# A change to a kernel

A Trainium2 kernel in Tile. Each change is traced through the code before it is run; then its result is given, and at the end why.

## The inputs

From the reference program:

~~~python
D_MODEL = 1024
BATCH = 1
SEQ = 512
DEPTH = 2
DEC_BATCH = 8
DEC_SEQ = 1
PAST_LEN = 1024
PAGE_SIZE = 128
N_MIXERS = 2
N_ATTN_LAYERS = (DEPTH + 1) // 2
N_SSM_LAYERS = DEPTH // 2
ATTN_GROUPS = ((128, 1), (512, 4), (2048, 16))
N_ATTN_GROUPS = len(ATTN_GROUPS)
ATTN_HEADS = 16
HEAD_DIM = D_MODEL // ATTN_HEADS
ATTN_WIDTH = ATTN_HEADS * HEAD_DIM
ATTN_IN_WIDTH = N_ATTN_GROUPS * 3 * ATTN_WIDTH
ROPE_THETA = 10000.0
SCALE = HEAD_DIM ** -0.5
D_INNER = 2 * D_MODEL
SSM_HEAD_DIM = 64
SSM_HEADS = D_INNER // SSM_HEAD_DIM
SSM_GROUPS = 8
HEADS_PER_GROUP = SSM_HEADS // SSM_GROUPS
D_STATE = 128
CONV_K = 4
CONV_DIM = D_INNER + 2 * SSM_GROUPS * D_STATE
SSM_IN_WIDTH = D_INNER + CONV_DIM + SSM_HEADS
SSD_CHUNK = 128
D_FF = 4 * D_MODEL
ALPHA = (2 * DEPTH) ** 0.25
BETA = (8 * DEPTH) ** -0.25
LN_EPS = 1e-5
RMS_EPS = 1e-5
kernel_name = 'hybrid_dilated_attn_ssd_decoder_step'
F32 = jnp.float32
~~~

The reference program's inputs, by name, type and shape:

~~~text
x_prompt: float32 [1, 512, 1024]
x_sample: float32 [8, 1, 1024]
cache_kv_w128: float32 [1, 8, 128, 2, 16, 64]
cache_kv_w512: float32 [1, 8, 512, 2, 16, 64]
cache_kv_w2048: float32 [1, 8, 1024, 2, 16, 64]
state_ssm: float32 [1, 8, 32, 64, 128]
state_conv: float32 [1, 8, 3, 4096]
attn_w_in: float32 [1, 1024, 9216]
attn_w_out: float32 [1, 1024, 1024]
ssm_w_in: float32 [1, 1024, 6176]
ssm_conv_w: float32 [1, 4, 4096]
ssm_conv_b: float32 [1, 4096]
ssm_dt_bias: float32 [1, 32]
ssm_a_log: float32 [1, 32]
ssm_d: float32 [1, 32]
ssm_norm_w: float32 [1, 2048]
ssm_w_out: float32 [1, 2048, 1024]
mlp_w1: float32 [2, 1024, 4096]
mlp_w2: float32 [2, 4096, 1024]
ln_mix_g: float32 [2, 1024]
ln_mix_b: float32 [2, 1024]
ln_ffn_g: float32 [2, 1024]
ln_ffn_b: float32 [2, 1024]
~~~

## The kernel

This version passes the check below. Parts that the changes do not touch are left out, as marked.

~~~python
import math
from contextlib import ExitStack
import concourse.bass as bass
import concourse.tile as tile
from concourse import mybir
from concourse._compat import with_exitstack
F32 = mybir.dt.float32
F32R = mybir.dt.float32r
I32 = mybir.dt.int32
AF = mybir.ActivationFunctionType
ALU = mybir.AluOpType
AX = mybir.AxisListType
PSUM = bass.MemoryType.PSUM
DRAM = bass.MemoryType.DRAM
P = 128
D = 1024
KD = D // P
SEQ = 512
NB = 8
NT = SEQ + NB
HALF = NT // 2
PAST = 1024
NH = 16
E = 64
SCALE = E ** -0.5
ALPHA = 4 ** 0.25
EPS = 1e-5
NEG = -1.0e30
C_ID, C_U, C_M0, C_M2, C_SEL, C_HM, C_COS, C_SIN, C_END = 0, 128, 256, 512, 640, 768, 770, 770 + NT, 770 + 2 * NT
NDB, NSB, NVB = 3, 3, 2
NU = 46
UW = 2 * NT
WRAW = 4
def cols(part):
    return part if isinstance(part, slice) else slice(part * HALF, (part + 1) * HALF)
class Lane:
    def __init__(self):
        self.todo = []
        self.cur = None
    def add(self, gen):
        self.todo.append(gen)
    def step(self, first):
        if self.cur is None:
            if first or not self.todo:
                return
            self.cur = self.todo.pop(0)
        try:
            next(self.cur)
        except StopIteration:
            self.cur = None
    @property
    def busy(self):
        return self.cur is not None or bool(self.todo)
class Slice:
    def __init__(self, srcs, kind="std", shape=None, uses=2):
        self.srcs, self.kind, self.shape, self.uses = srcs, kind, shape or (KD, P), uses
        self.raw, self.out = [], []
        self.loaded = self.done = self.last_use = None
class Net:
    def __init__(self, ctx, tc, ins, outs):
        self.ctx, self.tc, self.nc = ctx, tc, tc.nc
        self.I, self.O = ins, outs
        pool = lambda **kw: ctx.enter_context(tc.tile_pool(bufs=1, **kw))
# ... lines 64 to 81 left out
    def unit(self, name, dtype=F32):
        return self.up.tile([P, UW], dtype, name=name, tag="U", bufs=NU)
    def pair(self, name, dtype=F32):
        t = self.unit(name, dtype)
        return t[:, 0:NT], t[:, NT:UW]
    def lane(self, name):
        return self.lanes.setdefault(name, Lane())
    def after(self, n, fn):
        self.n_timers += 1
        self.timers.append((self.now + n, self.n_timers, fn))
    def run_lanes(self, timers):
        if timers:
            due = sorted(t for t in self.timers if t[0] <= self.now)
            self.timers = [t for t in self.timers if t[0] > self.now]
            for _, _, fn in due:
                fn()
        for lane in list(self.lanes.values()):
            lane.step(timers)
    def slot(self, work, evac):
        out = work() if work else None
        self.run_lanes(True)
        self.feed()
        if evac:
            evac(out)
        self.run_lanes(False)
        self.now += 1
    @property
    def pending(self):
        return bool(self.timers) or any(x.busy for x in self.lanes.values())
    def drain(self):
        while self.pending:
            self.slot(None, None)
    def feed(self, first=False):
        if self.half_split:
            self.split_lo()
        if self.n_split < len(self.slices):
# ... lines 118 to 120 left out
            used = sum(len(x.out) for x in self.w_live)
            if s.loaded is not None and (s.loaded < self.now or first) and used + need <= self.wbuf:
                self.split_hi(s)
                self.w_live.append(s)
                self.n_split += 1
        while self.n_load < len(self.slices):
            s = self.slices[self.n_load]
            self.raw_live = [x for x in self.raw_live if x.done is None or x.done >= self.now and not first]
            if sum(len(x.srcs) for x in self.raw_live) + len(s.srcs) > WRAW:
                break
            for src in s.srcs:
                t = self.unit("wraw")[:, 0:D]
                self.nc.sync.dma_start(out=t.rearrange("p (a b) -> p a b", a=s.shape[0]), in_=src)
                s.raw.append(t)
            s.loaded = self.now
            self.raw_live.append(s)
            self.n_load += 1
            if self.n_load > 8 and self.n_load % self.copy_every == 0:
                self.copy_some(1)
    def split_hi(self, s):
        nc = self.nc
        for _ in range(2 if s.kind == "qk" else 1):
            s.out.append((self.unit("whi", F32R)[:, 0:D], self.unit("wlo", F32R)[:, 0:D]))
        todo = []
        if s.kind == "qk":
            for ab in range(2):
                hi, lo = s.out[ab]
                for i, raw in enumerate(s.raw):
                    src = raw.rearrange("p (k h a e) -> p k h a e", k=KD, h=2, a=2)[:, :, :, ab, :]
                    dh = hi.rearrange("p (k i h e) -> p k i h e", k=KD, i=2, h=2)[:, :, i]
                    dl = lo.rearrange("p (k i h e) -> p k i h e", k=KD, i=2, h=2)[:, :, i]
                    nc.scalar.activation(out=dh, in_=src, func=AF.Copy)
                    todo.append((dl, src, dh))
        else:
            hi, lo = s.out[0]
            nc.scalar.activation(out=hi, in_=s.raw[0], func=AF.Copy)
            todo.append((lo, s.raw[0], hi))
        self.half_split = (s, todo)
    def split_lo(self):
        s, todo = self.half_split
        for lo, src, hi in todo:
            self.nc.vector.tensor_tensor(out=lo, in0=src, in1=hi.bitcast(F32), op=ALU.subtract)
        s.done = self.now
        self.half_split = None
    def weights(self, s, i=0, m=0, width=P):
        while s.done is None:
            self.feed(True)
        s.last_use = self.now
        s.uses -= 1
        hi, lo = s.out[i]
        return [(hi[:, at:at + P], lo[:, at:at + P]) for at in range(m * P, D, width)]
    def plan_copies(self):
        for src, dst, first, n in (
            (self.I["cache_kv_w2048"], self.O[9], 0, PAST),
            (self.I["cache_kv_w512"], self.O[8], 1, 511),
            (self.I["cache_kv_w128"], self.O[7], 1, 127),
        ):
            s = src[0].rearrange("b t k h e -> b t (k h e)")
            d = dst[0].rearrange("b t k h e -> b t (k h e)")
            step = 128
            for b in range(NB):
# ... lines 182 to 185 left out
    def copy_some(self, n):
        for _ in range(n):
            if self.copies:
                d, s = self.copies.pop()
                self.nc.sync.dma_start(out=d, in_=s)
    def split(self, hi, lo, src):
        self.nc.scalar.activation(out=hi, in_=src, func=AF.Copy)
        self.nc.vector.tensor_tensor(out=lo, in0=src, in1=hi.bitcast(F32), op=ALU.subtract)
    def bank(self, tag, name, bufs):
        return self.ps.tile([P, 512], F32, name=name, tag=tag, bufs=bufs)
    def dense(self, w, x, half):
        cs = cols(half)
        tag = self.dense_banks[self.n_dense % len(self.dense_banks)]
        self.n_dense += 1
        out = self.bank(tag, "psd", NDB if tag == "D" else NVB)[:, 0:cs.stop - cs.start]
        n = 0
        for (wh, wl), (xh, xl) in zip(w, x):
            for a, b in ((wh, xh), (wh, xl), (wl, xh)):
                self.nc.tensor.matmul(out, a, b[:, cs], start=n == 0, stop=n == 3 * len(w) - 1)
                n += 1
        return out
    def evac(self, out, in_):
        self.evac_turn += 1
        if self.evac_turn % 2:
            self.nc.scalar.activation(out=out, in_=in_, func=AF.Copy)
        else:
            self.nc.vector.tensor_copy(out, in_)
    def setup(self):
        nc = self.nc
        self.cb = self.cp.tile([P, C_COS], F32, name="cb")
        trig = self.unit("trig")
        self.ident = self.cb[:, C_ID:C_ID + P]
        self.upper = self.cb[:, C_U:C_U + P]
        self.m0 = self.cb[:, C_M0:C_M0 + 256]
        self.m2 = self.cb[:, C_M2:C_M2 + P]
        self.cossin = trig.rearrange("p (a t) -> p a t", a=2)
        self.sel = self.cb[0:2, C_SEL:C_SEL + P]
        self.hmask = self.cb[:, C_HM:C_HM + 2]
        nc.sync.dma_start(out=self.ident, in_=self.I["consts"][:, C_ID:C_ID + P])
        self.trig = trig
        self.ones_d = self.cp.tile([P, P], F32, name="ones_d")
        nc.vector.memset(self.ones_d, 1.0 / D)
        self.ones1 = self.cp.tile([P, 1], F32, name="ones1")
        nc.vector.memset(self.ones1, 1.0)
        self.mhalf = self.cp.tile([P, 8], F32, name="mhalf")
        nc.vector.memset(self.mhalf, -0.5)
        self.lng = self.cp.tile([P, 8, KD], F32, name="lng")
    def norm_params(self):
        nc = self.nc
        t = self.unit("lnrows")[0:8, 0:D]
        for i, nm in enumerate(("ln_mix_g", "ln_mix_b", "ln_ffn_g", "ln_ffn_b")):
            nc.sync.dma_start(out=t[2 * i:2 * i + 2], in_=self.I[nm])
        for _ in range(6):
            yield
        b = self.bank("S", "lnT", NSB)
        for k in range(KD):
            nc.tensor.transpose(b[:, k * 8:(k + 1) * 8], t[:, k * P:(k + 1) * P], self.ident[0:8, 0:8])
        yield
        nc.vector.tensor_copy(self.lng, b[:, 0:64].rearrange("p (k r) -> p r k", k=KD))
        yield
    def load_x(self):
        nc = self.nc
        x = [self.pair("x", F32R) for _ in range(KD)]
        toks = [self.unit("xtok")[:, 0:D] for _ in range(4)]
        ts = self.unit("xtoks")[0:NB, 0:D]
        def load(i):
            nc.sync.dma_start(out=toks[i], in_=self.I["x_prompt"][0, i * P:(i + 1) * P, :])
        for i in range(3):
            load(i)
        self.feed(True)
        load(3)
        nc.sync.dma_start(out=ts, in_=self.I["x_sample"].rearrange("b o d -> (b o) d"))
# ... lines 258 to 266 left out
        def rest():
            for kk in range(0, KD, 4):
                b = self.bank("S", "xT", NSB)
                for k in range(4):
                    nc.tensor.transpose(b[:, k * P:(k + 1) * P], toks[3][:, (kk + k) * P:(kk + k + 1) * P], self.ident)
                for k in range(4):
                    self.split(x[kk + k][0][:, c:SEQ], x[kk + k][1][:, c:SEQ], b[:, k * P:(k + 1) * P])
            b = self.bank("S", "xTs", NSB)
            for k in range(KD):
                nc.tensor.transpose(b[:, k * NB:(k + 1) * NB], ts[:, k * P:(k + 1) * P], self.ident[0:NB, 0:NB])
            for k in range(KD):
                self.split(x[k][0][:, SEQ:NT], x[k][1][:, SEQ:NT], b[:, k * NB:(k + 1) * NB])
        self.after(0, rest)
        return x
    def token_sums(self, bank, at, src, ones, n):
        for i in range(0, n, P):
            t0 = min(i, n - P)
            self.nc.tensor.matmul(bank[:, at + i // P:at + i // P + 1], src[:, t0:t0 + P], ones, start=True, stop=True)
    def rstd(self, name, bank, at, n):
        nb = -(-n // P)
        v = self.sp.tile([P, 2, 5], F32, name=name, tag=name, bufs=2)
        self.nc.scalar.activation(out=v[:, 0, 0:nb], in_=bank[:, at:at + nb], func=AF.Copy)
        self.nc.gpsimd.tensor_tensor(out=v[:, 1, 0:nb], in0=v[:, 0, 0:nb], in1=self.mhalf[:, 0:nb], op=ALU.pow)
        return v[:, 1]
    def to_rows(self, bank, v, i, t0, n):
        self.nc.tensor.matmul(bank[:, t0:t0 + n], v[:, i:i + 1].broadcast_to((P, P)), self.ident[:, P - n:P], start=True, stop=True)
    def norm(self, acc, total, x, which, layer, half):
        nc = self.nc
        cs = slice(half * HALF, (half + 1) * HALF)
        bank = self.bank("S", "ln", NSB)
        row = bank[:, 0:HALF]
        yield
        nc.tensor.matmul(row, self.ones_d, total, start=True, stop=True)
# ... lines 300 to 310 left out
        for _ in range(3):
# ... lines 312 to 315 left out
        for _ in range(3 if which == layer == half == 0 else 1):
# ... lines 317 to 351 left out
    def attn_layer(self, plan):
# ... lines 353 to 360 left out
        def part(k):
            parts[k] = self.pair("opart", F32R)
            self.split(parts[k][0], parts[k][1], o[k])
        def residual(m):
            if m % 2 == 0:
                acc.extend(self.pair("acc"))
            nc.vector.tensor_tensor(out=acc[m], in0=x[m][0].bitcast(F32), in1=x[m][1].bitcast(F32), op=ALU.add)
# ... lines 368 to 386 left out
        self.copy_every = 2
        def out_slot(ks, m, half, evac):
            def work():
                w = []
                for i in ks:
                    w += self.weights(sl_out[i][m // 4], m=m % 4, width=512)
                return self.dense(w, [parts[k] for i in ks for k in (2 * i, 2 * i + 1)], half)
            self.slot(work, evac)
# ... lines 395 to 406 left out
    def add_to(self, acc, m, half, alpha=None, total=None):
        nc = self.nc
        cs = cols(half)
        def f(ps):
            a = acc[m][:, cs]
            if alpha:
                nc.vector.scalar_tensor_tensor(out=a, in0=a, scalar=alpha, in1=ps, op0=ALU.mult, op1=ALU.add)
            else:
                nc.vector.tensor_tensor(out=a, in0=a, in1=ps, op=ALU.add)
            if total is not None:
                if m == 1:
                    nc.vector.tensor_tensor(out=total, in0=acc[0][:, cs], in1=a, op=ALU.add)
                elif m > 1:
                    nc.vector.tensor_tensor(out=total, in0=total, in1=a, op=ALU.add)
        return f
    def finish_sublayer(self, last, acc, which, layer):
        x = [self.pair("x", F32R) for _ in range(KD)]
        self.dense_banks = "DDDVV"
        tot = self.unit("ln_tot")
        self.wbuf = max(self.wbuf, 10)
        for half in range(2):
            total = tot[:, half * HALF:(half + 1) * HALF]
            for m in range(KD):
                last(m, half, self.add_to(acc, m, half, total=total))
            self.lane("N").add(self.norm(acc, total, x, which, layer, half))
        return x
    def mlp_plan(self, layer):
        w1 = self.I["mlp_w1"][layer].rearrange("(k p) (q m f) -> p k q m f", p=P, q=4, m=KD)
        w2 = self.I["mlp_w2"][layer].rearrange("(q k p) (m f) -> p q k m f", p=P, q=4, m=KD)
        sl1, sl2 = [], []
        for q in range(4):
            sl1.append([Slice([w1[:, :, q, m]]) for m in range(KD)])
            sl2.append([Slice([w2[:, q, :, m]]) for m in range(KD)])
            self.slices += sl1[-1] + sl2[-1]
        return sl1, sl2
    def mlp(self, plan, x, acc):
# ... lines 443 to 446 left out
        for q in range(4):
            h = [self.pair("hid", F32R) for _ in range(KD)]
            def hidden(m, half):
                cs = slice(half * HALF, (half + 1) * HALF)
                def f(ps):
                    t = self.unit("relu")[:, 0:2 * HALF].rearrange("p (i t) -> p i t", i=2)
                    nc.scalar.activation(out=t[:, 0], in_=ps, func=AF.Relu)
                    nc.scalar.activation(out=t[:, 1], in_=t[:, 0], func=AF.Square)
                    def hi():
                        nc.scalar.activation(out=h[m][0][:, cs], in_=t[:, 1], func=AF.Copy)
                    def lo():
                        nc.vector.tensor_tensor(out=h[m][1][:, cs], in0=t[:, 1], in1=h[m][0][:, cs].bitcast(F32), op=ALU.subtract)
                    if q == 3 and m == KD - 1 and half:
                        hi()
                        lo()
                    else:
                        self.after(1, hi)
                        self.after(1 if m == KD - 1 else 2, lo)
                return f
            order = [(m, half) for half in range(2) for m in range(KD)] if q == 0 else [(m, half) for m in range(KD) for half in range(2)]
# ... lines 467 to 474 left out
    def project_qk(self, g, x, cur, sqk):
        nc = self.nc
        F1, F2 = self.pair("F")
        if g != 1:
            cur["K2"] = list(self.pair("K"))
        K = cur["K2"].pop(0)
        cur["F1"][g], cur["F2"][g] = F1, K
        m = {}
        def rope_a(half):
            def f(p1):
                c0 = half * HALF
                m[half] = self.unit("ropem").rearrange("p (i t) -> p i t", i=4)
                nc.vector.tensor_tensor(out=m[half][:, 0:2], in0=p1.unsqueeze(1).broadcast_to((P, 2, HALF)),
                                        in1=self.cossin[:, :, c0:c0 + HALF], op=ALU.mult)
            return f
        def rope_b(half):
            def f(p2):
                c0 = half * HALF
                cs = slice(c0, c0 + HALF)
                t = m[half]
                nc.vector.tensor_tensor(out=t[:, 2:4], in0=p2.unsqueeze(1).broadcast_to((P, 2, HALF)),
                                        in1=self.cossin[:, :, cs], op=ALU.mult)
                nc.vector.tensor_tensor(out=F1[:, cs], in0=t[:, 0], in1=t[:, 3], op=ALU.subtract)
                nc.vector.tensor_tensor(out=F2[:, cs], in0=t[:, 2], in1=t[:, 1], op=ALU.add)
                if half:
                    self.after(1, gather)
                    self.after(2, heads)
            return f
        def gather():
            lo, hi = slice(0, 64), slice(64, P)
            nc.scalar.activation(out=K[lo], in_=F1[hi], func=AF.Copy)
            nc.scalar.activation(out=K[hi], in_=F2[hi], func=AF.Copy)
            nc.scalar.activation(out=F1[hi], in_=F2[lo], func=AF.Copy)
        def heads():
            kz = self.unit("Kz")[:, 0:2 * SEQ].rearrange("p (h t) -> p h t", h=2)
            src = K[:, 0:SEQ] if g == 0 else K[:, 0:SEQ].rearrange("p (m r) -> p r m", r=4)
            for h in range(2):
                dst = kz[:, h] if g == 0 else kz[:, h].rearrange("p (r m) -> p r m", r=4)
                nc.scalar.activation(out=dst, in_=src, func=AF.Copy, scale=self.hmask[:, h:h + 1])
            cur["Kz"][g] = kz
        for half in range(2):
            self.slot(lambda: self.dense(self.weights(sqk, 0), x, half), rope_a(half))
            self.slot(lambda: self.dense(self.weights(sqk, 1), x, half), rope_b(half))
    def project_v(self, g, x, cur, sv):
        if g != 1:
            cur["V2"] = list(self.pair("V"))
        V = cur["V"][g] = cur["V2"].pop(0)
        def keep_v(half):
            def f(pv):
                self.nc.scalar.activation(out=V[:, half * HALF:(half + 1) * HALF], in_=pv, func=AF.Copy)
            return f
        for half in range(2):
            self.slot(lambda: self.dense(self.weights(sv), x, half), keep_v(half))
    def blocks(self, t, g):
        if g == 0:
            return [t[:, i * P:(i + 1) * P] for i in range(4)]
        return [t[:, r:SEQ:4] for r in range(4)]
    NK = (P, P, 67)
    CACHE = (("cache_kv_w128", 1, P), ("cache_kv_w512", 4, P), ("cache_kv_w2048", 16, 64))
    def load_cache(self, c, g, kv, cur):
        nm, step, n = self.CACHE[g]
        src = self.I[nm][0].rearrange("b t k (c h) e -> t b k c (h e)", h=2)
        src = src[0:(n - 1) * step + 1:step, :, :, c, :]
        t = self.unit("cache")[:, 0:D].rearrange("p (b f) -> p b f", b=NB)
        self.nc.sync.dma_start(out=t[0:n], in_=src[:, :, kv, :])
        cur["cv" if kv else "ck"][g] = t
    def new_rows(self, c, g, cur, bank, at, ts):
        nc = self.nc
        n = len(ts)
        rows = self.sp.tile([NB, 3, P], F32, name="newrows", tag="newrows", bufs=2)[:, 0:n]
        nc.scalar.activation(out=rows, in_=bank[0:NB, 0:n * P].rearrange("p (t f) -> p t f", t=n), func=AF.Copy)
        ks = self.O[7 + g][0].rearrange("b t k (c h) e -> b t k c (h e)", h=2)
        def store():
            nc.sync.dma_start(out=cur["scr"][at:at + n, g].rearrange("t b f -> b t f"), in_=rows)
            i = max(at, 1)
            nc.sync.dma_start(out=ks[:, ks.shape[1] - 1, i - 1:at + n - 1, c, :], in_=rows[:, i - at:])
            cur["stored"].add((g, at + n))
        self.after(1, store)
    def attn_values(self, c, g, cur, late=True):
        nc = self.nc
        V = cur["V"][g]
        vb = self.blocks(V, g)
        if g != 1:
            cur["Vt2"] = list(self.pair("Vt"))
        Vt = cur["Vt2"].pop(0)[:, 0:SEQ].rearrange("p (i f) -> p i f", i=4)
        out = self.O[2 + g][0, 0].rearrange("t k (c h) e -> t k c (h e)", h=2)[:, :, c, :]
        b = self.bank("S", "vT", NSB)
        for i in range(4):
            nc.tensor.transpose(b[:, i * P:(i + 1) * P], vb[i], self.ident)
        if late:
            bn = self.bank("S", "nT", NSB)
            nc.tensor.transpose(bn[0:NB, 0:P], V[:, SEQ:NT], self.ident)
        yield
        nc.scalar.activation(out=Vt.rearrange("p i f -> p (i f)"), in_=b, func=AF.Copy)
        cur["Vt"][g] = Vt
        if late:
            self.new_rows(c, g, cur, bn, 2, [V])
        def store():
            if g == 0:
                nc.sync.dma_start(out=out[:, 1, :], in_=Vt[:, 3, :])
            else:
                nc.sync.dma_start(out=out.rearrange("(m r) k f -> m r k f", r=4)[:, :, 1, :], in_=Vt)
        self.after(1, store)
        yield
    def attn_scores(self, c, g, cur, o, late):
        nc = self.nc
        F1, F2 = cur["F1"][g], cur["F2"][g]
        kb = self.blocks(F2, g)
        out = self.O[2 + g][0, 0].rearrange("t k (c h) e -> t k c (h e)", h=2)[:, :, c, :]
        self.load_cache(c, g, 0, cur)
        if not late:
            yield from self.attn_values(c, g, cur, False)
        if late:
            yield
            yield
        bk = self.bank("S", "kT", NSB)
        natural = lambda t: t.rearrange("p (h a e) -> p a h e", h=2, a=2)
        ident = self.ident.rearrange("p (a h e) -> p a h e", a=2, h=2)
        for i in ((3,) if g == 0 else range(4)):
            nc.tensor.transpose(natural(bk[:, i * P:(i + 1) * P]), kb[i], ident)
        ts = [F1, F2] if late else [F1, F2, cur["V"][g]]
        bn = self.bank("S", "nT", NSB)
        for i, t in enumerate(ts):
            row = bn[0:NB, i * P:(i + 1) * P]
            if i < 2:
                nc.tensor.transpose(natural(row), t[:, SEQ:NT], ident)
            else:
                nc.tensor.transpose(row, t[:, SEQ:NT], self.ident)
        yield
        if g == 0:
            cur["scr"] = self.dp.tile([3, 3, NB, P], F32, name="newscr", tag="newscr", bufs=2)
            cur["ss"] = self.sp.tile([P, 3, 16], F32, name="ss", tag="ss", bufs=2)
            cur["st"] = self.sp.tile([P, 2, 4, 2, 3, 2], F32, name="st", tag="st", bufs=2)
        scr, ss = cur["scr"], cur["ss"]
        self.new_rows(c, g, cur, bn, 0, ts)
        if g != 1:
            cur["Kt2"] = list(self.pair("Kt"))
        Kt = cur["Kt2"].pop(0)[:, 0:SEQ].rearrange("p (i f) -> p i f", i=4)
        if g == 0:
            nc.vector.tensor_copy(Kt[:, 3, :], bk[:, 3 * P:4 * P])
        else:
            nc.vector.tensor_copy(Kt.rearrange("p i f -> p (i f)"), bk)
        def store():
            if g == 0:
                nc.sync.dma_start(out=out[:, 0, :], in_=Kt[:, 3, :])
            else:
                nc.sync.dma_start(out=out.rearrange("(m r) k f -> m r k f", r=4)[:, :, 0, :], in_=Kt)
        nk = self.NK[g]
        old = 64 if g == 2 else P
        def spread():
            if g == 2:
                nc.sync.dma_start(out=cur["ck"][2][64:nk], in_=scr[1])
            cur["qb"] = self.unit("qb")[:, 0:D].rearrange("p (b f) -> p b f", b=NB)
            nc.sync.dma_start(out=cur["qb"][0:old], in_=scr[0, g].unsqueeze(0).broadcast_to((old, NB, P)))
            if g == 2:
                nc.sync.dma_start(out=cur["qb"][64:nk], in_=scr[0])
        def prod():
            q = cur["qb"]
            nc.vector.tensor_tensor(out=q[0:nk], in0=q[0:nk], in1=cur["ck"][g][0:nk], op=ALU.mult)
            cur["qp", g] = q
        def total():
            nc.vector.tensor_reduce(out=ss[0:nk, g, :], in_=cur["qp", g][0:nk].rearrange("p b (h e) -> p (b h) e", h=2), axis=AX.X, op=ALU.add)
        self.after(1, store)
        self.after(3, spread)
        self.after(5, prod)
        self.after(6, total)
        if g == 2:
            for i, d in ((0, 4), (1, 6), (2, 7)):
                self.after(d, lambda i=i: self.load_cache(c, i, 1, cur))
            self.after(7, lambda: self.lane("C").add(self.attn_sample(c, cur, o)))
        yield
        st = cur["st"]
        neg = self.sp.tile([P, 2, 4], F32, name="neg", tag="neg", bufs=2)
        kz = cur["Kz"][g]
        both = lambda t: t.rearrange("p (h k) -> p h k", h=2)
        pts = []
        for js in ((0,), (1,), (2,), (3,)) if g == 0 else ((0, 1), (2, 3)):
            if not pts:
                pts = list(self.pair("prob"))
            pt = pts.pop(0)
            b = self.bank("S", "s", NSB)
            tiles, q0 = [], 0
            for j in js:
                if g == 0:
                    n = P if j == 0 else 2 * P
                    k0 = max(j - 1, 0) * P
                    q, ks = F1[:, j * P:(j + 1) * P], slice(k0, k0 + n)
                    mask = self.m0[:, 2 * P - n:2 * P]
                else:
                    n = P
                    q, ks = F1[:, j:SEQ:4], slice(j * P, (j + 1) * P)
                    mask = self.m0[:, P:2 * P] if g == 1 else self.m2
                nc.tensor.matmul(both(b[:, q0:q0 + 2 * n]), q, kz[:, :, ks], start=True, stop=True)
                for h in range(2):
                    cs = slice(q0, q0 + n)
                    tiles.append((b[:, cs], pt[:, cs], mask, st[:, 1 if g else 0, j, h, g], neg[:, h, j:j + 1]))
                    for i in range(n // P):
                        key = j if g else j - (n // P - 1) + i
                        cur["P"][g, h, j, key] = pt[:, q0 + i * P:q0 + (i + 1) * P]
                    q0 += n
            a, j1 = 1 if g else 0, js[-1] + 1
            mx, ng = st[:, a, js[0]:j1, :, g, 0], neg[:, :, js[0]:j1].rearrange("p h j -> p j h")
            yield
            for sc, pr, mask, one, _ in tiles:
                nc.vector.tensor_tensor_reduce(out=pr, in0=sc, in1=mask, scale=1.0, scalar=NEG,
                                               op0=ALU.add, op1=ALU.max, accum_out=one[:, 0:1])
            nc.vector.tensor_scalar(out=ng, in0=mx, scalar1=-SCALE, scalar2=None, op0=ALU.mult)
            self.after(1, lambda tiles=tiles: self.exps(tiles))
            yield
        if g == 0:
            def turn():
                for j in range(4):
                    nc.gpsimd.dma_start(out=st[32 * j:32 * j + 32, 1, :, :, 0], in_=st[:, 0, j, :, 0])
            self.after(3, turn)
        if g == 2:
            self.after(2, lambda: self.lane("B").add(self.attn_apply(c, cur, o)))
    def exps(self, tiles):
        for _, pr, _, st, ng in tiles:
            self.nc.scalar.activation(out=pr, in_=pr, func=AF.Exp, scale=SCALE, bias=ng, accum_out=st[:, 1:2])
    def attn_apply(self, c, cur, o):
        nc = self.nc
# ... lines 696 to 698 left out
        for _ in range(6 if c < KD - 1 else 11):
            yield
        v = st.rearrange("p a j h g x -> p (a j h) g x")
        fac = self.sp.tile([P, 2, 4, 2, 3], F32, name="fac", tag="fac")
        f = fac.rearrange("p a j h g -> p (a j h) g")
        den = self.sp.tile([P, 16, 3], F32, name="den", tag="den")
        m = self.sp.tile([P, 2, 16], F32, name="facm", tag="facm")
        row = lambda i: m[:, i].unsqueeze(2).broadcast_to((P, 16, 3))
        nc.vector.tensor_reduce(out=m[:, 0], in_=v[:, :, :, 0], axis=AX.X, op=ALU.max)
        nc.vector.tensor_tensor(out=f, in0=v[:, :, :, 0], in1=row(0), op=ALU.subtract)
        nc.scalar.activation(out=f, in_=f, func=AF.Exp, scale=SCALE)
        yield
        yield
        nc.vector.tensor_tensor(out=den, in0=f, in1=v[:, :, :, 1], op=ALU.mult)
        nc.vector.tensor_reduce(out=m[:, 1], in_=den, axis=AX.X, op=ALU.add)
        nc.vector.reciprocal(out=m[:, 1], in_=m[:, 1])
        nc.vector.tensor_tensor(out=f, in0=f, in1=row(1), op=ALU.mult)
        groups, blocks = [], []
        for j in range(4):
            keys = (0,) if j == 0 else (j - 1, j)
            blocks += [(0, j, i, i == keys[0], i == keys[-1]) for i in keys]
        groups = [blocks[0:4], blocks[4:7]]
        blocks = [(g, r, r, g == 1, g == 2) for r in range(4) for g in (1, 2)]
        groups += [blocks[0:4], blocks[4:8]]
        def scale(i):
            for g, j, key, _, _ in groups[i]:
                for h in range(2):
                    pt = cur["P"][g, h, j, key]
                    f = fac[:, 1 if g else 0, j, h, g:g + 1]
                    if h:
                        nc.scalar.activation(out=pt, in_=pt, func=AF.Copy, scale=f)
                    else:
                        nc.vector.tensor_scalar(out=pt, in0=pt, scalar1=f, scalar2=None, op0=ALU.mult)
        scale(0)
        yield
        yield
# ... lines 735 to 738 left out
        def products(n):
            for _ in range(min(n, len(pv))):
                bank, h, j, vt, pr, first, last = pv.pop(0)
                hs = slice(64 * h, 64 * h + 64)
                nc.tensor.matmul(bank[hs, j * P:(j + 1) * P], vt[:, hs], pr, start=first, stop=last)
        for i, grp in enumerate(groups):
            new = []
            for h in range(2):
                b = self.bank("S", "pT", NSB)
                for n, (g, j, key, _, _) in enumerate(grp):
                    nc.tensor.transpose(b[:, n * P:(n + 1) * P], cur["P"][g, h, j, key], self.ident)
                products(4)
                yield
                if h == 0:
                    pT = self.pair("pT")
                w = len(grp) * P
                self.evac(pT[h][:, 0:w], b[:, 0:w])
                new.append(pT[h][:, 0:SEQ].rearrange("p (i f) -> p i f", i=4))
                if h == 0 and i + 1 < len(groups):
                    scale(i + 1)
                yield
            while any(g not in cur["Vt"] for g, _, _, _, _ in grp):
                yield
                yield
# ... lines 763 to 765 left out
        while pv:
            products(4)
            yield
            yield
        nc.scalar.activation(out=o[c][:, 0:SEQ], in_=oN, func=AF.Copy)
        yield
        ov = o[c][:, 0:SEQ].rearrange("p (m r) -> p m r", r=4)
        nc.vector.tensor_tensor(out=ov, in0=ov, in1=oR.rearrange("p (r m) -> p m r", r=4), op=ALU.add)
        yield
    def attn_sample(self, c, cur, o):
# ... lines 776 to 784 left out
        sm = self.sp.tile([16, 8], F32, name="sm", tag="sm")
        pr = self.sp.tile([16, 3 * P], F32, name="spr", tag="spr")
# ... lines 787 to 800 left out
        sp = self.sp.tile([P, 3, 16], F32, name="sp", tag="sp")
# ... lines 802 to 827 left out
    def ssd_params(self):
# ... lines 829 to 835 left out
        nw = self.sp.tile([16, P], F32, name="nwrows", tag="nwrows")
        nc.sync.dma_start(out=nw, in_=self.I["ssm_norm_w"].rearrange("l (j p) -> (l j) p", p=P))
        dd = self.sp.tile([2, 16], F32, name="drows", tag="drows")
        nc.sync.dma_start(out=dd, in_=self.I["ssm_d"].rearrange("l (j h) -> (l h) j", h=2))
        self.dtb = self.sp.tile([P, 2, 32], F32, name="dtb", tag="dtb")
# ... lines 841 to 843 left out
        for _ in range(8):
# ... lines 845 to 859 left out
        self.nwd = self.sp.tile([P, 2, 16], F32, name="nwd", tag="nwd")
        nc.vector.tensor_copy(self.nwd.rearrange("p a j -> p (a j)"), b[:, 0:32])
        nc.vector.tensor_scalar(out=cv[:, :, 24:29], in0=cv[:, :, 24:29], scalar1=0.5, scalar2=None, op0=ALU.mult)
        cs = self.sp.tile([P, 32, NB], F32, name="cs", tag="cs")
# ... lines 864 to 870 left out
        self.cs = cs
        self.ones256 = self.sp.tile([P, P], F32, name="ones256", tag="ones256")
        nc.vector.memset(self.ones256, 1.0 / 256.0)
        self.onesf = self.sp.tile([P, P], F32, name="onesf", tag="onesf")
        nc.vector.memset(self.onesf, 1.0)
        self.dtx = self.sp.tile([P, 16, NB], F32, name="dtx", tag="dtx")
        yield
    def ssd_dt(self, dtT):
        nc = self.nc
        NC = 4
        small = lambda nm, sh: self.sp.tile([P] + sh, F32, name=nm, tag=nm)
# ... lines 882 to 921 left out
        scr = self.dp.tile([2, 32, NB], F32, name="dtscr", tag="dtscr")
# ... lines 923 to 937 left out
        self.acs = self.dp.tile([32, SEQ], F32, name="acs", tag="acs")
# ... lines 939 to 946 left out
        for _ in range(6):
# ... lines 948 to 951 left out
    def conv(self, raw, t, ti):
        nc = self.nc
        w = self.cv[:, ti, 24:29]
        nc.scalar.activation(out=t[:, 0:SEQ], in_=raw[:, 0:SEQ], func=AF.Identity, scale=w[:, 3:4], bias=w[:, 4:5])
        def taps():
            nc.vector.scalar_tensor_tensor(out=t[:, SEQ:NT], in0=raw[:, SEQ:NT], scalar=w[:, 3:4], in1=self.cs[:, ti], op0=ALU.mult, op1=ALU.add)
            for j in (1, 2, 3):
                nc.vector.scalar_tensor_tensor(out=t[:, j:SEQ], in0=raw[:, 0:SEQ - j], scalar=w[:, 3 - j:4 - j], in1=t[:, j:SEQ], op0=ALU.mult, op1=ALU.add)
        self.after(1, taps)
# ... lines 961 to 968 left out
        both = lambda g, tiles: [(sl[g][i], g, i, half) for i in tiles for half in range(2)]
# ... lines 970 to 984 left out
        for s, _, _, _ in order:
# ... lines 986 to 996 left out
        def keep_dt(half):
            def f(ps):
                nc.scalar.activation(out=dtT[96:P, half * HALF:(half + 1) * HALF], in_=ps[96:P], func=AF.Copy)
                if half:
                    self.lane("D").add(self.ssd_dt(dtT))
            return f
        def out_slot(s, i, m, half, evac):
            ks = range(4 * i, 4 * i + 4)
            while any(k not in parts for k in ks):
                self.slot(None, None)
            self.slot(lambda: self.dense(self.weights(s, m=m % 2, width=256), [parts[k] for k in ks], half), evac)
# ... lines 1008 to 1017 left out
        def end(m, half, evac):
            ss = (2, 3) if half else (3,)
            self.slot(lambda: self.dense([w for i in ss for w in self.weights(last[i - 2][m // 2], m=m % 2, width=256)],
                                         [parts[k] for i in ss for k in range(4 * i, 4 * i + 4)], half), evac)
# ... lines 1022 to 1024 left out
        cur = {"g": g, "parts": parts, "ab": {}, "z": 0}
        conv_tile = (16 + g, 24 + g, 2 * g, 2 * g + 1)
        raws, outs = [], []
        def keep(i, half):
            cs = slice(half * HALF, (half + 1) * HALF)
            def f(ps):
                nc.scalar.activation(out=raws[i][:, cs], in_=ps, func=AF.Copy)
                if half:
                    self.conv(raws[i], outs[i], conv_tile[i])
                    if i == 3:
                        self.after(2, lambda: self.lane("A").add(self.ssd_front(cur, raws, outs)))
            return f
        def gate(i, half):
            z = cur["zz"][i - 4][:, half * HALF:(half + 1) * HALF]
            def f(ps):
                nc.scalar.activation(out=z, in_=ps, func=AF.Tanh, scale=0.5)
                def times():
                    nc.vector.scalar_tensor_tensor(out=z, in0=z, scalar=1.0, in1=ps, op0=ALU.add, op1=ALU.mult)
                    cur["z"] += 1
                self.after(1, times)
            return f
        def evac(i, half):
            if half == 0:
                if i in (0, 2):
                    raws.extend(self.pair("raw"))
                    outs.extend(self.pair("conv"))
                if i == 4:
                    cur["zz"] = self.pair("zz")
            return (gate if i > 3 else keep)(i, half)
        return evac
    def ssd_front(self, cur, raws, outs):
        nc = self.nc
        g = cur["g"]
        B, C = outs[0], outs[1]
        X = outs[2:4]
# ... lines 1060 to 1067 left out
        def silu():
            for i in range(4):
                nc.vector.scalar_tensor_tensor(out=outs[i], in0=raws[i], scalar=1.0, in1=outs[i], op0=ALU.add, op1=ALU.mult)
        self.after(1, silu)
        def store():
            for a, n, c in ((0, 256, 256 * g), (256, P, 2048 + P * g), (384, P, 3072 + P * g)):
                nc.sync.dma_start(out=self.O[6][0, 0, :, c:c + n], in_=rows[0:3, a:a + n])
                nc.sync.dma_start(out=self.O[11][0, :, 2, c:c + n], in_=rows[3:11, a:a + n])
        self.after(1, store)
        def load_ab(j):
            t = self.unit("ab").rearrange("p (h l) -> p h l", h=2)[:, :, 0:SEQ]
            h0 = 4 * g + 2 * j
            nc.sync.dma_start(out=t, in_=self.acs[h0:h0 + 2].unsqueeze(0).broadcast_to((P, 2, SEQ)))
            cur["ab"][j] = t
# ... lines 1082 to 1089 left out
        bcr = self.sp.tile([NB, 2, P], F32, name="bcr", tag="bcr")
        nc.scalar.activation(out=bcr, in_=b[0:NB, 0:2 * P].rearrange("p (t f) -> p t f", t=2), func=AF.Copy)
        pbc = self.sp.tile([P, NB], F32, name="pbc", tag="pbc", bufs=2)
# ... lines 1093 to 1117 left out
        cur.update(pbc=pbc, btok=btok, C=C, X=X)
# ... lines 1119 to 1121 left out
        cur.update(y1=y1, ea=ea, hst=hst, el={})
        def decays(j):
            ab = cur["ab"][j]
            h0 = 4 * g + 2 * j
            el = self.sp.tile([P, 2, 2, 4], F32, name="el", tag="el", bufs=4)
# ... lines 1127 to 1137 left out
            def more():
                nc.scalar.activation(out=el, in_=el, func=AF.Exp)
                for c in range(4):
                    t = ab[:, 0, c * P:(c + 1) * P]
                    nc.vector.tensor_scalar(out=t, in0=t, scalar1=self.acum[:, c, h0:h0 + 1], scalar2=0.0, op0=ALU.subtract, op1=ALU.min)
                self.after(1, lambda: nc.scalar.activation(out=ab[:, 0], in_=ab[:, 0], func=AF.Exp))
# ... lines 1144 to 1160 left out
            def weigh(ab=ab, el=el, xw=xw, xdt=xdt):
                nc.vector.tensor_tensor(out=v4(xw[:, 0:SEQ]), in0=v4(xdt[:, 0:SEQ]),
                                        in1=el[:, 1].rearrange("p h c -> p c h").unsqueeze(3).broadcast_to((P, 4, 2, E)), op=ALU.mult)
                nc.vector.tensor_tensor(out=ab, in0=ab, in1=cbm[:, 0:SEQ].unsqueeze(1).broadcast_to((P, 2, SEQ)), op=ALU.mult)
# ... lines 1165 to 1172 left out
    def ssd_back(self, cur):
# ... lines 1174 to 1176 left out
        for j in range(2):
# ... lines 1178 to 1186 left out
            def run(h4=h4, el=el):
                for c in (1, 2, 3):
                    for h in range(2):
                        a = c * P + 64 * h
                        nc.vector.scalar_tensor_tensor(out=h4[:, a:a + 64], in0=h4[:, a - P:a - P + 64], scalar=el[:, 0, h, c:c + 1],
                                                       in1=h4[:, a:a + 64], op0=ALU.mult, op1=ALU.add)
            self.after(1, run)
            def new_tokens(j=j):
                st = cur["st", j]
                nc.vector.tensor_tensor(out=st, in0=st, in1=cur["Cb"], op=ALU.mult)
# ... lines 1197 to 1218 left out
            if j == 0:
                cur["bc"] = self.sp.tile([P, NB], F32, name="bcs", tag="bcs", bufs=2)
# ... lines 1221 to 1224 left out
            def new_out(j=j, t=t, y1=y1):
                ys = self.sp.tile([P, 2, NB], F32, name="ys", tag="ys", bufs=2)
                xs = X[j][:, SEQ:NT]
                dtx = self.dtx[:, t]
                nc.vector.tensor_reduce(out=ys[:, 0], in_=cur["st", j], axis=AX.X, op=ALU.add)
                nc.vector.tensor_tensor(out=dtx, in0=xs, in1=self.dts[:, 0, t], op=ALU.mult)
                nc.vector.tensor_tensor(out=ys[:, 0], in0=ys[:, 0], in1=self.dts[:, 1, t], op=ALU.mult)
                nc.vector.tensor_tensor(out=ys[:, 1], in0=dtx, in1=cur["bc"], op=ALU.mult)
                nc.vector.tensor_tensor(out=ys[:, 0], in0=ys[:, 0], in1=ys[:, 1], op=ALU.add)
                nc.vector.scalar_tensor_tensor(out=y1[:, SEQ:NT], in0=xs, scalar=self.nwd[:, 1, t:t + 1], in1=ys[:, 0], op0=ALU.mult, op1=ALU.add)
            def gated(j=j, y1=y1):
                if cur["z"] < 2 * j + 2:
                    return self.after(1, gated)
                zz = cur["zz"][j]
                nc.vector.scalar_tensor_tensor(out=y1, in0=y1, scalar=0.5, in1=zz, op0=ALU.mult, op1=ALU.mult)
                self.after(1, lambda: nc.scalar.activation(out=zz, in_=y1, func=AF.Square))
                if j:
                    self.after(2, lambda: self.lane("R").add(self.ssd_rms(cur)))
# ... lines 1243 to 1245 left out
    def ssd_rms(self, cur):
# ... lines 1247 to 1253 left out
        for _ in range(2):
# ... lines 1255 to 1261 left out
        fin = self.sp.tile([P, 2, P], F32, name="fin", tag="fin", bufs=2)
# ... lines 1263 to 1323 left out
    def ln_rows(self):
        self.grow = [self.unit("lnrow")[:, 0:D] for _ in range(2)]
        for t, nm in zip(self.grow, ("ln_ffn_g", "ln_ffn_b")):
            self.nc.sync.dma_start(out=t, in_=self.I[nm][1:2, :].broadcast_to((P, D)))
    def norm_out(self, y, ready, blocks):
        nc = self.nc
        st = self.sp.tile([P, len(blocks), 2, 6], F32, name="bnst", tag="bnst", bufs=2)
        mv = self.sp.tile([P, 3, 4], F32, name="bnmv", tag="bnmv", bufs=2)
# ... lines 1332 to 1344 left out
        for i, (t0, n, _) in enumerate(blocks):
# ... lines 1346 to 1351 left out
        for i, (t0, n, _) in enumerate(blocks):
            m = mv[0:n, i]
            nc.vector.scalar_tensor_tensor(out=m[:, 2:3], in0=m[:, 0:1], scalar=-1.0, in1=m[:, 3:4], op0=ALU.mult, op1=ALU.mult)
        for i, (t0, n, _) in enumerate(blocks):
# ... lines 1356 to 1380 left out
                def evac(ps, add=self.add_to(acc, m, cut)):
                    add(ps)
                    ready.append(m)
# ... lines 1384 to 1386 left out
    def run(self):
        with self.tc.manual_schedule():
# ... lines 1389 to 1392 left out
            self.bscr = [self.dp.tile([2, NB, P], F32, name=f"bscr{g}") for g in range(8)]
# ... lines 1394 to 1404 left out
def tile_kernel(ctx: ExitStack, tc: tile.TileContext, ins, outs):
    Net(ctx, tc, ins, outs).run()
_INS = ['x_prompt', 'x_sample', 'cache_kv_w128', 'cache_kv_w512', 'cache_kv_w2048', 'state_ssm', 'state_conv',
        'attn_w_in', 'attn_w_out', 'ssm_w_in', 'ssm_conv_w', 'ssm_conv_b', 'ssm_dt_bias', 'ssm_a_log', 'ssm_d',
        'ssm_norm_w', 'ssm_w_out', 'mlp_w1', 'mlp_w2', 'ln_mix_g', 'ln_mix_b', 'ln_ffn_g', 'ln_ffn_b']
_OUTS = [((1, 512, 1024), 'float32'), ((8, 1, 1024), 'float32'),
# ... lines 1411 to 1432 left out
def kernel(**inputs):
# ... lines 1434 to 1442 left out
    for name, a in given.items():
        arrays[f"in_{name}_dram"] = a
        ins[name] = nc.dram_tensor(f"in_{name}_dram", a.shape, _mybir.dt.from_np(a.dtype), kind="ExternalInput").ap()
    for i, (shape, dtype) in enumerate(_OUTS):
        dt = _mybir.dt.from_np(_np.dtype(dtype))
        outs.append(nc.dram_tensor(f"out_{i}_dram", shape, dt, kind="ExternalOutput").ap())
# ... lines 1449 to 1453 left out
~~~

## The check

Each version is built for the chip and then run in the instruction-level simulator with its race detector on. The run must end, and the outputs must be finite and agree with the reference within bounds. A version can fail by a data race, a semaphore race, a deadlock, NaN or inf, wrong values, a read of memory that it has not written, or a refusal by the build. The simulator fills memory that was never written with NaN and refuses most reads of bytes that still belong to an earlier tile. Tile gives a tile its slot at its first write; tiles of one tag take their slots in the order in which the code first writes them, while other ready work may be reordered; a deadlock over slots is found when the kernel is built. The race detector takes semaphore waits and drains, with what follows from them, as order. Queue order serves between TensorE's matmuls and transposes, except in the row-tile case below; on another engine it does not order a compute instruction's write after an earlier compute instruction's read, whatever the distance. It also counts as data races, when nothing orders them, two engines on one PSUM bank and 32-partition quadrant, reads included; two matmuls from different row tiles of one tiling mode into one bank and quadrant; and two Pool instructions in which different Q7 cores both read or both write the same 16 partitions, the cores being counted from each operand's start partition. A wait on an engine's compute instruction covers its earlier compute instructions. Most reads of SBUF or PSUM bytes last written under another tensor's name are refused, padding included.

## Change 1, to the kernel above

~~~diff
--- before.py
+++ after.py
@@ -147,8 +147,8 @@
                 hi, lo = s.out[ab]
                 for i, raw in enumerate(s.raw):
                     src = raw.rearrange("p (k h a e) -> p k h a e", k=KD, h=2, a=2)[:, :, :, ab, :]
-                    dh = hi.rearrange("p (k i h e) -> p k i h e", k=KD, i=2, h=2)[:, :, i]
-                    dl = lo.rearrange("p (k i h e) -> p k i h e", k=KD, i=2, h=2)[:, :, i]
+                    dh = hi.rearrange("p (k h i e) -> p k i h e", k=KD, i=2, h=2)[:, :, i]
+                    dl = lo.rearrange("p (k h i e) -> p k i h e", k=KD, i=2, h=2)[:, :, i]
                     nc.scalar.activation(out=dh, in_=src, func=AF.Copy)
                     todo.append((dl, src, dh))
         else:
@@ -498,20 +498,18 @@
                 nc.vector.tensor_tensor(out=F2[:, cs], in0=t[:, 2], in1=t[:, 1], op=ALU.add)
                 if half:
                     self.after(1, gather)
-                    self.after(2, heads)
             return f
         def gather():
-            lo, hi = slice(0, 64), slice(64, P)
-            nc.scalar.activation(out=K[lo], in_=F1[hi], func=AF.Copy)
-            nc.scalar.activation(out=K[hi], in_=F2[hi], func=AF.Copy)
-            nc.scalar.activation(out=F1[hi], in_=F2[lo], func=AF.Copy)
-        def heads():
-            kz = self.unit("Kz")[:, 0:2 * SEQ].rearrange("p (h t) -> p h t", h=2)
-            src = K[:, 0:SEQ] if g == 0 else K[:, 0:SEQ].rearrange("p (m r) -> p r m", r=4)
             for h in range(2):
-                dst = kz[:, h] if g == 0 else kz[:, h].rearrange("p (r m) -> p r m", r=4)
-                nc.scalar.activation(out=dst, in_=src, func=AF.Copy, scale=self.hmask[:, h:h + 1])
-            cur["Kz"][g] = kz
+                a, b = slice(64 * h, 64 * h + 32), slice(64 * h + 32, 64 * h + 64)
+                for d, s in ((a, F1[b]), (b, F2[b])):
+                    if g == 0:
+                        nc.scalar.activation(out=K[d], in_=s, func=AF.Copy)
+                    else:
+                        nc.scalar.activation(out=K[d, 0:SEQ].rearrange("p (r m) -> p r m", r=4),
+                                             in_=s[:, 0:SEQ].rearrange("p (m r) -> p r m", r=4), func=AF.Copy)
+                        nc.scalar.activation(out=K[d, SEQ:NT], in_=s[:, SEQ:NT], func=AF.Copy)
+                nc.scalar.activation(out=F1[b], in_=F2[a], func=AF.Copy)
         for half in range(2):
             self.slot(lambda: self.dense(self.weights(sqk, 0), x, half), rope_a(half))
             self.slot(lambda: self.dense(self.weights(sqk, 1), x, half), rope_b(half))
@@ -579,7 +577,7 @@
     def attn_scores(self, c, g, cur, o, late):
         nc = self.nc
         F1, F2 = cur["F1"][g], cur["F2"][g]
-        kb = self.blocks(F2, g)
+        kb = [F2[:, i * P:(i + 1) * P] for i in range(4)]
         out = self.O[2 + g][0, 0].rearrange("t k (c h) e -> t k c (h e)", h=2)[:, :, c, :]
         self.load_cache(c, g, 0, cur)
         if not late:
@@ -588,18 +586,13 @@
             yield
             yield
         bk = self.bank("S", "kT", NSB)
-        natural = lambda t: t.rearrange("p (h a e) -> p a h e", h=2, a=2)
-        ident = self.ident.rearrange("p (a h e) -> p a h e", a=2, h=2)
         for i in ((3,) if g == 0 else range(4)):
-            nc.tensor.transpose(natural(bk[:, i * P:(i + 1) * P]), kb[i], ident)
+            nc.tensor.transpose(bk[:, i * P:(i + 1) * P], kb[i], self.ident)
         ts = [F1, F2] if late else [F1, F2, cur["V"][g]]
         bn = self.bank("S", "nT", NSB)
         for i, t in enumerate(ts):
             row = bn[0:NB, i * P:(i + 1) * P]
-            if i < 2:
-                nc.tensor.transpose(natural(row), t[:, SEQ:NT], ident)
-            else:
-                nc.tensor.transpose(row, t[:, SEQ:NT], self.ident)
+            nc.tensor.transpose(row, t[:, SEQ:NT], self.ident)
         yield
         if g == 0:
             cur["scr"] = self.dp.tile([3, 3, NB, P], F32, name="newscr", tag="newscr", bufs=2)
@@ -645,8 +638,6 @@
         yield
         st = cur["st"]
         neg = self.sp.tile([P, 2, 4], F32, name="neg", tag="neg", bufs=2)
-        kz = cur["Kz"][g]
-        both = lambda t: t.rearrange("p (h k) -> p h k", h=2)
         pts = []
         for js in ((0,), (1,), (2,), (3,)) if g == 0 else ((0, 1), (2, 3)):
             if not pts:
@@ -664,7 +655,9 @@
                     n = P
                     q, ks = F1[:, j:SEQ:4], slice(j * P, (j + 1) * P)
                     mask = self.m0[:, P:2 * P] if g == 1 else self.m2
-                nc.tensor.matmul(both(b[:, q0:q0 + 2 * n]), q, kz[:, :, ks], start=True, stop=True)
+                for h in range(2):
+                    hs = slice(64 * h, 64 * h + 64)
+                    nc.tensor.matmul(b[:, q0 + h * n:q0 + (h + 1) * n], q[hs], F2[hs, ks], start=True, stop=True)
                 for h in range(2):
                     cs = slice(q0, q0 + n)
                     tiles.append((b[:, cs], pt[:, cs], mask, st[:, 1 if g else 0, j, h, g], neg[:, h, j:j + 1]))
~~~

### Trace

1. The diff in its order.
 - `split_hi`: the views `dh`, `dl` go from column order (k i h e) to (k h i e). They touch `whi`/`wlo` units.
 - `project_qk`: `heads` and its timer go, and with them the `Kz` units of tag U. `gather` now runs per head over 32-partition slices. It touches F1, F2 and K, and for g != 0 it stores K's prompt columns grouped by residue.
 - `attn_scores`, `kb`: contiguous blocks of K in place of `self.blocks`.
 - `attn_scores`, transposes: plain outputs into `kT` and `nT` with the plain identity.
 - `attn_scores`: `kz` and `both` go.
 - Score matmul: one matmul of contraction 128 becomes two of contraction 64, on partitions 0:64 and 64:128, into one bank of tag S.

2. `split_hi`. The raw slice is `"p (k h a e) -> p k h a e"`, h=2, a=2, so 128 columns give e=32. With `[:, :, :, ab, :]` the source is [128, 8, 2, 32]. The new `dh` is "p k i h e" with `[:, :, i]`, also [128, 8, 2, 32], with steps 128, 64 and 1. For i=0 it covers columns h*64 to h*64+31 of each k, for i=1 the next 32. The two fills are disjoint and together cover all 1024 columns, so no unwritten weight column remains. `dl` has the same map as `dh`, so `tensor_tensor(out=lo, in0=src, in1=hi...)` pairs like with like. The legality is that of a three-dimensional free pattern on ScalarE and VectorE. This closes.

3. Which rows the projection then produces. `weights` hands out `hi[:, at:at + P]`, whose column is the output partition. For i=0 (query) and i=1 (key), F1 after the rotation holds partitions 0:32 query first half of head 0, 32:64 key first half of head 0, 64:96 query of head 1, 96:128 key of head 1. F2 holds the second halves in the same places. The trig rows depend on e in period 32 if the constants follow the earlier layout, where each 32-row group was also one head's half of q or k. `_consts` is left out, but both layouts have four groups of 32 rows with the same e inside, so the rotation needs no change if the table repeats every 32 rows. That is the natural form, since all four groups took the same angles before.

4. `gather`. For h=0: a=0:32, b=32:64. `K[a] <- F1[b]` is the key's first half, `K[b] <- F2[b]` the second half, then `F1[b] <- F2[a]` puts the query's second half behind its first. For h=1: a=64:96, b=96:128, likewise. So F1 is the query and K the key, each in natural order (h, a, e). Does the write of `F1[b]` overtake the read of it for K? Both are ScalarE instructions over tracked tiles, and Tile records the write-after-read and generates the semaphore, so it closes. Each operand covers 32 partitions from a multiple of 32, with input and output of the same length.

5. Columns of K. For g=0 all NT=520 columns are copied. For g=1,2 the prompt columns 0:512 are written by `"p (r m)"` with r=4 from `"p (m r)"`: column r*128+m takes token 4m+r. Columns 512:520 are a separate copy. Every K column on all 128 partitions is written under K's own name. `kb[i]` for g=1 is K[:, 128i:128i+128], the tokens of residue i, which equals what `self.blocks` selected earlier with `t[:, r:SEQ:4]`. For g=0 the contiguous block 3 is unchanged.

6. Transposes. Rows were in (a h e) order and needed `natural`; now F1 and K are in (h a e) order, so the plain transpose yields natural columns. At `bn`, the [128, 8] slice goes to `bn[0:NB, i*P:(i+1)*P]` with the full identity, as V already does. Values agree with the stores and with `new_rows`. This closes.

7. Removal of `heads`. `kz` has no printed reader left; `cur["Kz"]` is only an unused entry. `self.hmask` loses its printed use. The U tag loses one unit per group, which lessens slot pressure. The scores now wait on K and F1, whose writers are the gather copies and, for F1, also `rope_b` on VectorE, and Tile tracks those. The lane's start time is in left-out lines, but K was already read by the `kT` transpose before, at an earlier yield than the scores, and its writers remain at `after(1, ...)`.

8. The score matmuls. For g=0, j=0: n=128, q0=0. h=0 issues `matmul(b[:, 0:128], F1[0:64, 0:128], K[0:64, 0:128])`; h=1 issues `matmul(b[:, 128:256], F1[64:128, 0:128], K[64:128, 0:128])`. Middle trip, j=2: n=256, outputs `b[:, 0:256]` and `b[:, 256:512]`, keys 128:384. Last trip for g=2, js=(2,3): n=128, four matmuls at columns 0, 128, 256 and 384, alternating between partitions 0:64 and 64:128. Shapes are legal: the output is at most 512 columns and the operands start at 0 and 64. Values are right too, because contracting one head's 64 rows equals contracting 128 rows with the other head's keys zeroed. `start=True` on the second clears only bits, not the first's data, and neither accumulates.

9. Does anything order the two? The contraction starts at partition 0 for h=0 and 64 for h=1, so the row position in the array differs: two row tiles of 64 rows in one tiling mode. Each output has M=128 partitions, hence all four quadrants, and `b = self.bank("S", "s", NSB)` is a single [128, 512] fp32 tile, exactly one 2 KiB bank. The column ranges are disjoint, but the Trainium skill on PSUM says that different row tiles may not access one bank at the same time, and measures the same bank and quadrant as an error even across writes of the array alone; it leaves synchronisation to software. Its TensorE page adds that matmuls on distinct row groups run concurrently, starting about 4 ns apart. Is there an intervening wait? Between the two calls the loop `for h in range(2)` contains only `hs = slice(...)`. Tile gives two TensorE instructions queue order only, and the check accepts queue order except across row tiles. No semaphore or drain stands between them. The suspicion does not close.

10. Remaining places. The `exps`, masks and `tiles` slices keep their indices: head h at `q0 + h*n`, matching `q0 += n` per head. VectorE reads of the bank wait on the matmuls through Tile. `products` writes with `vt[:, hs]`, contraction 128, so those differ in column tile, not row tile.

11. Weighing. Layout, legality and coverage hold on the printed lines. The fault is the pair of row-tile matmuls into one bank and all its quadrants, present from the first score block of the first head pair and on every schedule. Nothing found refuses the build, and the numbers would otherwise agree, so the forecast is that the race detector reports a PSUM conflict between the two score matmuls.

Verdict before the run: it fails with a data race (chance of passing: 4 in 100).

### Result

The version failed with a data race.

~~~text
PsumBankConflict: PSUM bank conflict (core 0): PE WRITE(s_563) and the earlier PE WRITE(s_563) both use PSUM bank 5, partitions 0-31, and nothing orders them: the earlier instruction is PE instruction #273 and engine PE is only synchronized with PE instructions through #220. PSUM collision: two Tensor Engine matmuls from different row tiles (stationary operands at SBUF partitions 0 and 64, tiling mode 64x128) write the same PSUM bank quadrant (partitions 0-127 and 0-127) without ordering. The PE array runs different row tiles of one tiling mode concurrently; on trn2 this is NRT error 1004 (PSUM_COLLISION) at 4 or more fp32 columns per matmul and silently wrong sums at 1-2 columns.
Prior Instruction I-564 :  PE Matmult wait:S[Activation_49]>=47 out=[dt.float32@s_563_set:[[512, 128], [1, 128]]] in=[dt.float32@K_157_set:[[1040, 64], [1, 128]], dt.float32@F_156_set:[[1040, 64], [1, 128]]] start_tensor_calc=True stop_tensor_calc=True tile_size=(64, 128) tile_position=(0, 0) 
Current Instruction I-565 :  PE Matmult out=[dt.float32@s_563_set+128:[[512, 128], [1, 128]]] in=[dt.float32@K_157_set+66560:[[1040, 64], [1, 128]], dt.float32@F_156_set+66560:[[1040, 64], [1, 128]]] start_tensor_calc=True stop_tensor_calc=True tile_size=(64, 128) tile_position=(64, 0)  update:S[PE_49]+=2
~~~

## Trying a fix

Step 9 found this: I-564 and I-565 are the two heads' matmuls, with operands at partitions 0 and 64, both writing s_563 in bank 5. PE instruction #273 is unordered because PE is synchronized only through #220. A repair must supply a semaphore wait between the heads.

~~~diff
--- before.py
+++ after.py
@@ -645,5 +645,5 @@
             pt = pts.pop(0)
             b = self.bank("S", "s", NSB)
-            tiles, q0 = [], 0
+            tiles, second, q0 = [], [], 0
             for j in js:
                 if g == 0:
@@ -656,7 +656,6 @@
                     q, ks = F1[:, j:SEQ:4], slice(j * P, (j + 1) * P)
                     mask = self.m0[:, P:2 * P] if g == 1 else self.m2
-                for h in range(2):
-                    hs = slice(64 * h, 64 * h + 64)
-                    nc.tensor.matmul(b[:, q0 + h * n:q0 + (h + 1) * n], q[hs], F2[hs, ks], start=True, stop=True)
+                nc.tensor.matmul(b[:, q0:q0 + n], q[0:64], F2[0:64, ks], start=True, stop=True)
+                second.append((b[:, q0 + n:q0 + 2 * n], q[64:P], F2[64:P, ks]))
                 for h in range(2):
                     cs = slice(q0, q0 + n)
@@ -669,7 +668,10 @@
             mx, ng = st[:, a, js[0]:j1, :, g, 0], neg[:, :, js[0]:j1].rearrange("p h j -> p j h")
             yield
-            for sc, pr, mask, one, _ in tiles:
-                nc.vector.tensor_tensor_reduce(out=pr, in0=sc, in1=mask, scale=1.0, scalar=NEG,
-                                               op0=ALU.add, op1=ALU.max, accum_out=one[:, 0:1])
+            for h in range(2):
+                for sh, qh, kh in second if h else ():
+                    nc.tensor.matmul(sh, qh, kh, start=True, stop=True)
+                for sc, pr, mask, one, _ in tiles[h::2]:
+                    nc.vector.tensor_tensor_reduce(out=pr, in0=sc, in1=mask, scale=1.0, scalar=NEG,
+                                                   op0=ALU.add, op1=ALU.max, accum_out=one[:, 0:1])
             nc.vector.tensor_scalar(out=ng, in0=mx, scalar1=-SCALE, scalar2=None, op0=ALU.mult)
             self.after(1, lambda tiles=tiles: self.exps(tiles))
~~~

Head 1's matmuls now follow VectorE's reads of head 0 in the same bank. Tile serializes two engines on one bank, so PE waits for those reads, which waited for head 0's matmuls. Bank count and yields stay the same, and every wait points backward in code order, so no slot deadlock should arise. `tiles[h::2]` keeps the heads apart. The remaining risk is a layout fault in a left-out line, such as the trig table, hidden by the first failure. Chance of passing: 84 in 100.

The patched version passed the check.

The run confirms that the wait through VectorE's reads orders the two row tiles, and that the layout agrees with the reference; the patched version was not run on a chip. This cures the fault: in one bank, head 1's matmuls must be ordered with head 0's matmuls and with VectorE's reads of head 0, and this wait orders them with both. It gives up the overlap of the two heads' matmuls. The cause's "must supply a semaphore wait" is too strong: a bank for each head would also do.

## Why change 1 failed

The deciding rule stands in the message and on the Trainium skill's PSUM page: different row tiles may not use one bank at the same time, and software has to keep them apart. Before the change, one 128-row matmul served both heads against the masked `kz`, so the score products did not use two row tiles. The fault is one that a chip would meet: these writes are at least 128 fp32 columns, and the skill measures error 1004 from 4 up (this kernel was not run on a chip).

The trace in hindsight. The forecast was right, and by the real cause; step 9 decided it. Recounted, steps 2, 5 and 8 hold: view steps 128, 64, 1; residue blocks of 128 columns; keys 128:384 for j = 2. Step 3 rests on `_consts`, left out, for the repeat of the angle table every 32 rows. The patched version leaves that code, the gather and the transposes unchanged and passes, which bears out the layout of steps 2 to 6 within the check's bounds. No second fault showed.

To carry over. When one full-height matmul is split into matmuls on partition ranges such as 0:64 and 64:128, check that the pieces write different PSUM banks or different 32-partition quadrants, or that a semaphore wait or a drain orders them, since on shared quadrants neither disjoint columns of one bank nor queue order separates row tiles of one tiling mode.
